# A change to a kernel

A Trainium2 kernel in Tile. Each change is traced through the code before it is run; then its result is given, and at the end why.

## The inputs

From the reference program:

~~~python
D_MODEL = 1024
BATCH = 1
SEQ = 256
DEPTH = 4
N_MIXERS = 3
NORM_EPS = 1e-6
HG_HEADS = 8
HG_DK = D_MODEL // HG_HEADS
HG_DV = D_MODEL // HG_HEADS
HG_HK = HG_HEADS * HG_DK
HG_HV = HG_HEADS * HG_DV
HG_CHUNK = 16
FOX_HEADS = 16
FOX_DH = D_MODEL // FOX_HEADS
FOX_BLOCK = 128
SSM_DI = 2 * D_MODEL
SSM_HEADDIM = 64
SSM_HEADS = SSM_DI // SSM_HEADDIM
SSM_GROUPS = 8
SSM_STATE = 128
SSM_CONV = 4
SSM_CHUNK = 64
SSM_CONV_DIM = SSM_DI + 2 * SSM_GROUPS * SSM_STATE
SSM_IN = 2 * SSM_DI + 2 * SSM_GROUPS * SSM_STATE + SSM_HEADS
PEER_HEADS = 8
PEER_NKEYS = 128
PEER_EXPERTS = PEER_NKEYS * PEER_NKEYS
PEER_DKEY = 256
PEER_HALF = PEER_DKEY // 2
PEER_TOPK = 16
PEER_TOKEN_BLOCK = 128
N_HGRN = (DEPTH + 2) // 3
N_FOX = (DEPTH + 1) // 3
N_SSM = DEPTH // 3
kernel_name = 'hgrn2_fox_ssd_peer_interleaved_trunk'
_drawn_inputs = setup_inputs
def setup_inputs(seed: int = 0) -> dict:
    key = jax.random.key(seed)
    k = jax.random.split(key, 24)
    f32 = jnp.float32
    def nrm(i, shape, scale):
        return jax.random.normal(k[i], shape, f32) * scale
    dsc = D_MODEL ** -0.5
    dt0 = jnp.exp(jax.random.uniform(k[15], (N_SSM, SSM_HEADS), f32, math.log(1e-3), math.log(1e-1)))
    return {
        'x': nrm(0, (BATCH, SEQ, D_MODEL), 1.0),
        'norm_mix': 1.0 + nrm(1, (DEPTH, D_MODEL), 0.02),
        'norm_ffn': 1.0 + nrm(2, (DEPTH, D_MODEL), 0.02),
        'norm_final': 1.0 + nrm(3, (D_MODEL,), 0.02),
        'hgrn_lb_logits': nrm(4, (DEPTH, HG_HK), 0.5),
        'hgrn_w_in': nrm(5, (N_HGRN, D_MODEL, 2 * HG_HK + 2 * HG_HV), dsc),
        'hgrn_gnorm': 1.0 + nrm(6, (N_HGRN, HG_DV), 0.02),
        'hgrn_w_out': nrm(7, (N_HGRN, HG_HV, D_MODEL), HG_HV ** -0.5),
        'fox_w_in': nrm(8, (N_FOX, D_MODEL, 3 * D_MODEL + FOX_HEADS), dsc),
        'fox_b_f': jax.random.uniform(k[9], (N_FOX, FOX_HEADS), f32, 1.0, 6.0),
        'fox_w_out': nrm(10, (N_FOX, D_MODEL, D_MODEL), dsc),
        'ssm_w_in': nrm(11, (N_SSM, D_MODEL, SSM_IN), dsc),
        'ssm_conv_w': nrm(12, (N_SSM, SSM_CONV, SSM_CONV_DIM), SSM_CONV ** -0.5),
        'ssm_conv_b': nrm(13, (N_SSM, SSM_CONV_DIM), 0.02),
        'ssm_dt_bias': dt0 + jnp.log(-jnp.expm1(-dt0)),
        'ssm_a_log': jnp.log(jax.random.uniform(k[14], (N_SSM, SSM_HEADS), f32, 1.0, 16.0)),
        'ssm_d': 1.0 + nrm(16, (N_SSM, SSM_HEADS), 0.1),
        'ssm_gnorm': 1.0 + nrm(17, (N_SSM, SSM_DI), 0.02),
        'ssm_w_out': nrm(18, (N_SSM, SSM_DI, D_MODEL), SSM_DI ** -0.5),
        'peer_w_q': nrm(19, (DEPTH, D_MODEL, PEER_HEADS * PEER_DKEY), dsc),
        'peer_keys': nrm(20, (DEPTH, PEER_HEADS, 2, PEER_NKEYS, PEER_HALF), PEER_HALF ** -0.5),
        'peer_u': nrm(21, (DEPTH, PEER_EXPERTS, D_MODEL), dsc),
        'peer_v': nrm(22, (DEPTH, PEER_EXPERTS, D_MODEL), 0.05),
    }
def setup_inputs(seed=0):
    import zlib
    import numpy as np
    out = dict(_drawn_inputs(seed))
    spreads = {}
    factors = {'norm_ffn': 7.294, 'norm_final': 3.001, 'hgrn_gnorm': 2.963, 'ssm_gnorm': 3.658}
    for name, (base, spread) in spreads.items():
        noise = np.random.default_rng([zlib.crc32(name.encode()), seed]).standard_normal(out[name].shape)
        drawn = base * np.exp(spread * noise) if base else spread * noise
        out[name] = __import__('jax').numpy.asarray(drawn.astype(out[name].dtype))
    for name, factor in factors.items():
        out[name] = (out[name] * factor).astype(out[name].dtype)
    return out
~~~

## The kernel

This version passes the check below. Parts that the changes do not touch are left out, as marked.

~~~python
from contextlib import ExitStack
from itertools import chain
import numpy as np
import concourse.bass as bass
import concourse.tile as tile
from concourse import mybir
from concourse._compat import with_exitstack
F32 = mybir.dt.float32
BF16 = mybir.dt.bfloat16
I32 = mybir.dt.int32
U32 = mybir.dt.uint32
U8 = mybir.dt.uint8
AF = mybir.ActivationFunctionType
OP = mybir.AluOpType
AX = mybir.AxisListType
P = 128
T = 256
D = 1024
DC = D // P
DEPTH = 4
EPS = 1e-6
UNIT = 2048
HALF = UNIT // 2
TOPK = 16
NQ = TOPK // 2
NGB = 7
# ... lines 27 to 37 stand in the diff
SPAN = 56
MOST = ((3.6, 2), (3.5, 2), (2.8, 2), (3.4, 2), (99, 0), (99, 0), (2.8, 2), (2.8, 2))
CONST = {}
def _constants():
    p = np.arange(P)[:, None]
    f = np.arange(P)[None, :]
    chunk_f = f // 32
    tri = (p <= f)
    tri256 = (p <= np.arange(256)[None, :])
    mid = chunk_f * 32 + 15
    rb = []
    rb.append(tri.astype(np.float32))
    rb.append(tri.astype(np.float32) - (p <= mid))
    cols = np.concatenate([np.arange(0, 32), np.arange(64, 96)])[None, :]
    rb.append(((p > cols) & (p < (cols // 32 + 1) * 32)).astype(np.float32))
    cols = np.arange(0, 64)[None, :]
    rb.append(((p > cols) & (p < 64)).astype(np.float32))
    cols = np.concatenate([np.arange(32, 64), np.arange(96, 128)])[None, :]
    rb.append(((p <= cols) & (p >= (cols // 32) * 32)).astype(np.float32))
# ... lines 57 to 66 stand in the diff
    off, arrs = 0, []
    for name, a in parts:
        a = np.ascontiguousarray(a.astype(np.float32))
# ... lines 70 to 76 stand in the diff
    a = w.reshape(c // 4, 4, P, n // 512, 512).transpose(3, 0, 2, 1, 4)
    return np.ascontiguousarray(a).reshape((n // 512) * (c // 4), P, UNIT)
def _out_units(w):
    k, n = w.shape
    c = k // P
    a = w.reshape(c // 4, 4, P, n // 512, 512).transpose(0, 3, 2, 1, 4)
    return np.ascontiguousarray(a).reshape((n // 512) * (c // 4), P, UNIT)
def _cols(v):
    return np.ascontiguousarray(v.reshape(-1, P).T)
def _rows(v):
    r = np.zeros((P, 32), np.float32)
    r[:, :v.shape[0]] = v[None]
    return r
PARAMS = {}
UNITS = {}
def _layout(x, norm_mix, norm_ffn, norm_final, hgrn_lb_logits, hgrn_w_in, hgrn_gnorm, hgrn_w_out,
            fox_w_in, fox_b_f, fox_w_out, ssm_w_in, ssm_conv_w, ssm_conv_b, ssm_dt_bias, ssm_a_log,
            ssm_d, ssm_gnorm, ssm_w_out, peer_w_q, peer_keys, peer_u, peer_v):
    a = {}
    a["x"] = np.ascontiguousarray(x.reshape(2, P, D))
    a["last"] = np.ascontiguousarray(norm_final[None])
    def cols(w, *cuts):
        return np.concatenate([w[:, c * 512:(c + 1) * 512] for c in cuts], axis=1)
    for j in range(2):
        a[f"hg{j}"] = np.concatenate([_in_units(cols(hgrn_w_in[j], 2, 3, 0, 1, 4, 5, 6, 7)), _out_units(hgrn_w_out[j])])
    w = fox_w_in[0]
    a["fox"] = np.concatenate([_in_units(cols(w, 4, 5, 0, 2, 1, 3)), _out_units(fox_w_out[0])])
    w2 = ssm_w_in[0]
    a["ssm"] = np.concatenate([_in_units(cols(w2, 8, 10, 4, 5, 9, 11, 6, 7, 0, 1, 2, 3)), _out_units(ssm_w_out[0])])
    for i in range(DEPTH):
        a["wq%d" % i] = _in_units(peer_w_q[i])
    def small(m):
        m = np.concatenate([m, np.zeros((m.shape[0], 32 - m.shape[1]), m.dtype)], axis=1)
# ... lines 110 to 122 stand in the diff
    off = 0
    for name, arr in parts:
# ... lines 125 to 131 stand in the diff
@with_exitstack
def trunk(ctx: ExitStack, tc: tile.TileContext, d: dict, out: bass.AP):
    nc = tc.nc
    SB = bass.MemoryType.PSUM
    cpool = ctx.enter_context(tc.tile_pool(name="c", bufs=1))
    rawp = ctx.enter_context(tc.tile_pool(name="raw", bufs=NRAW))
    wk2 = ctx.enter_context(tc.tile_pool(name="wk2", bufs=2))
    psp = ctx.enter_context(tc.tile_pool(name="ps", bufs=4, space=SB))
    pjp = ctx.enter_context(tc.tile_pool(name="pj", bufs=2, space=SB))
    accp = ctx.enter_context(tc.tile_pool(name="acc", bufs=2, space=SB))
    ctx.enter_context(tc.manual_schedule())
    ncst = sum(n for _, n in CONST.values())
    npar = sum(n for _, n in PARAMS.values())
# ... lines 145 to 151 stand in the diff
    for name, n in sizes:
        at_[name] = arena[:, o_:o_ + n]
        o_ += n
    HB = [at_["h0"], at_["h1"]]
# ... lines 156 to 164 stand in the diff
            def f(o, *a, **k):
                dve[0] += 0.17 + 0.00102 * max([o.free_size()] + [i.free_size() for i in a if hasattr(i, "free_size")])
                return getattr(nc.vector, name)(o, *a, **k)
            return f
    vec = Vector()
    tm = vec.tensor_tensor
    stt = vec.scalar_tensor_tensor
    ghosts = (AF.Copy, AF.Identity, AF.Square, AF.Tanh)
    table = [None]
    def act(o, i, f, **k):
        if f not in ghosts:
            table[0] = f
        nc.scalar.activation(o, i, f, **k)
    def C(name):
        o, n = CONST[name]
        return cst[:, o:o + n]
    def PR(name):
# ... lines 182 to 192 stand in the diff
        pe[0] += max(0.27, 0.0017 * m.free_size())
        nc.tensor.matmul(o, w, m, start=start, stop=stop)
# ... lines 195 to 198 left out
    def hidden(s):
        return HB[(s - 1) % 2 if s else 0][:, 0:D]
    def spare_of(s):
        return HB[s % 2 if s else 1]
    def middle(kind):
        at = [len(EARLY[kind]) * UNIT]
        most = MIX - len(LATE[kind]) * UNIT
        def al(n):
            o = at[0]
            at[0] += n
            assert at[0] <= most, (kind, at[0], most)
            return mix[:, o:o + n]
        return al
    def outer(kind, t):
        at = [0 if t else MIX - len(LATE[kind]) * UNIT]
        most = len(EARLY[kind]) * UNIT if t else MIX
        def al(n):
            o = at[0]
            at[0] += n
            assert at[0] <= most, (kind, at[0], most)
            return mix[:, o:o + n]
# ... lines 220 to 226 stand in the diff
        else:
            return None
        return mix[:, o:o + UNIT]
# ... lines 230 to 233 left out
    for l in range(DEPTH):
        nm = ("hg%d" % (l // 3), "fox", "ssm", "hg%d" % (l // 3))[l]
        n = UNITS[KIND[l] if KIND[l] != "ssd" else "ssm"]
        for t in range(2):
# ... lines 238 to 244 stand in the diff
    asked = {("early", 0), ("soon", 0), ("late", 0), ("next", 0)}
    for u in range(28, len(stream)):
        t, l, i, where = places[u]
        if where is not None and not t:
            k = KIND[l]
            token = ("early" if i in EARLY[k] else "soon" if i in SOON[k] else "next" if i in NEXT[k] else "late"), l
            if token not in asked:
                asked.add(token)
                order.append(token)
        order.append(u)
    over = set()
    order.reverse()
    raws = {}
    pos = [0, 0]
    def loads():
        while order:
            u = order[-1]
            if u == "rest":
                nc.sync.dma_start(cst, d["const"])
                nc.sync.dma_start(par, d["par"])
            elif u == "keys":
                nc.sync.dma_start(keys, d["keys"][0].rearrange("p (g k) -> p g k", g=16))
# ... lines 267 to 279 left out
                    r = rawp.tile([P, UNIT], F32, name="raw")
# ... lines 281 to 305 left out
    def out_project(nm, yT, acc):
        n = len(yT)
        for g in range(n // 4):
            for e in range(2):
                if g == 0:
                    acc.append(pjp.tile([P, 512], F32, name="pj"))
# ... lines 312 to 315 left out
    later = deferred.append
# ... lines 317 to 327 left out
    class Plan:
# ... lines 329 to 343 left out
        def run(self, most, ahead):
            units = sorted(self.units, key=lambda u: u[0])
            units.reverse()
            for n in range(max(self.slots) + 1):
# ... lines 348 to 350 left out
                def due(m):
# ... lines 352 to 368 left out
    def turned(src, use, n=4):
        b = bank().rearrange("p (c t) -> p c t", c=4)
        for c in range(n):
            turn(b[:, c], src[:, c * P:(c + 1) * P])
        later(lambda: use(b))
    def normed(h, t, acc, row, xn, alone=False):
# ... lines 375 to 379 left out
        def add(e):
            if not alone:
                tm(h[:, es[e]], acc[e], h[:, es[e]], op=OP.add)
            elif e:
                vec.tensor_copy(h[:, es[e]], acc[e])
            else:
                nc.scalar.copy(h[:, es[e]], acc[e])
# ... lines 387 to 394 left out
        def scale():
            vec.reciprocal(r, r)
            for e in range(2):
# ... lines 398 to 405 left out
                else:
                    vec.tensor_scalar(xn[:, es[e]], h[:, es[e]], r, None, op0=OP.mult)
        def weighed(q, b):
            c = slice(4 * q, 4 * q + 4)
            tm(xT[:, c], b, weights[:, 8 * row + 4 * q:8 * row + 4 * q + 4].unsqueeze(2).to_broadcast([P, 4, P]), op=OP.mult)
        both = [lambda e=e: square(e) for e in range(2)]
        if last and t:
            both.insert(0, lambda: act(spare, eps, AF.Sqrt))
            for e in range(2):
                both.insert(2 + 2 * e, lambda e=e: tm(row[:, es[e]], src[e], row[:, es[e]], op=OP.mult))
            both.insert(3, lambda: vec.tensor_scalar(st[:, 3:4], st[:, 0:1], 1.0 / D, EPS, op0=OP.mult, op1=OP.add))
        elif acc is not None:
            adds = [lambda e=e: add(e) for e in range(2)]
            if alone:
                yield from slot(lambda: deferred.extend(adds))
# ... lines 421 to 424 left out
        yield from slot(lambda: deferred.extend(both))
        for f in (root, scale):
            yield from slot(lambda: later(f))
        if not last:
            yield from slot(*(lambda q=q: turned(xn[:, es[q]], lambda b: weighed(q, b)) for q in range(2)))
# ... lines 430 to 436 stand in the diff
        S = S.rearrange("p (h v) -> p h v", h=8)
        LB, OMLB = SG, LF
# ... lines 439 to 441 left out
        AT = al(D).rearrange("p (h t) -> p h t", h=8)
        V, KD = al(D), al(D)
        QE = KD.rearrange("p (h v) -> p h v", h=8)
        Y = [LF[:, q * 512:(q + 1) * 512] for q in range(2)]
        yT = K.rearrange("p (c t) -> p c t", c=8)
        ms = wk2.tile([P, 2, 4], F32, name="ms")
        rb = C("rb")
# ... lines 449 to 460 stand in the diff
            vec.tensor_reduce(w[:, :, 5:6], w[:, :, 0:4], axis=AX.X, op=OP.add)
            vec.tensor_reduce(w[:, :, 6:7], w[:, :, 1:l + 1], axis=AX.X, op=OP.add)
            vec.reciprocal(w[:, :, 5:6], w[:, :, 5:6])
            tm(w[:, :, 7:8], w[:, :, 6:7], w[:, :, 5:6], op=OP.mult)
            for q in range(2):
                b = bank()
                for k in range(4):
                    mm(b[:, k * P:(k + 1) * P], w[:, q * 4 + k, 7:8].to_broadcast([P, P]), ident, True, True)
                nc.scalar.copy(LB[:, sl[q]], b)
                act(OMLB[:, sl[q]], b, AF.Identity, scale=-1.0, bias=1.0)
        def blank():
            nc.gpsimd.memset(AT.rearrange("p h t -> p (h t)"), 0.0)
        def forget(g):
            act(K[:, sl[g]], ub.pop("f%d" % g), AF.Sigmoid)
        def bounded(g):
            if j:
                tm(K[:, sl[g]], K[:, sl[g]], OMLB[:, sl[g]], op=OP.mult)
                tm(K[:, sl[g]], K[:, sl[g]], LB[:, sl[g]], op=OP.add)
        def logs():
            act(LF, K, AF.Ln)
        def inputs():
            vec.tensor_scalar(K, K, -1.0, 1.0, op0=OP.mult, op1=OP.add)
# ... lines 483 to 500 left out
        def keys_turn(q):
            def factors(bk):
                tm(KM, bk, EI, op=OP.mult)
                for i, c in ((0, 0), (1, 2)):
                    tm(KX[:, :, i * 32:i * 32 + 32], bk[:, :, c * 32:c * 32 + 32],
                       E4[:, :, 256 + i * 32:256 + i * 32 + 32], op=OP.mult)
                tm(KX[:, :, 64:128], bk[:, :, 0:64], E4[:, :, 320:384], op=OP.mult)
            turned(K[:, sl[q]], factors)
        def queries_factors(q):
            qt = QT[:, q * 4:q * 4 + 4]
            tm(QM, qt, E4[:, :, P:2 * P], op=OP.mult)
            for i, c in ((0, 0), (1, 2)):
                tm(QX[:, :, i * 32:i * 32 + 32], qt[:, :, c * 32 + 32:c * 32 + 64],
                   E4[:, :, 384 + i * 32:384 + i * 32 + 32], op=OP.mult)
            tm(QX[:, :, 64:128], qt[:, :, 64:128], E4[:, :, 448:512], op=OP.mult)
            if t == 1:
                tm(QE[:, q * 4:q * 4 + 4], qt, E4[:, :, 0:P], op=OP.mult)
        def intra(q):
            ba = bank().rearrange("p (h n) -> p h n", h=4)
            for k in range(4):
                mm(ba[:, k], KM[:, k], QM[:, k], True, True)
                for i, c in ((0, 0), (1, 2)):
# ... lines 523 to 529 stand in the diff
                hs = slice((q * 4 + k) * P, (q * 4 + k + 1) * P)
                mm(b[:, k * P:(k + 1) * P], KD[:, hs], V[:, hs], True, True)
            later(lambda: nc.scalar.copy(S[:, q * 4:q * 4 + 4], b.rearrange("p (h v) -> p h v", h=4)))
        def heads_out(q):
            b = ob[q] = bank()
            for k in range(4):
                hh = q * 4 + k
                hs = slice(hh * P, (hh + 1) * P)
                o = b[:, k * P:(k + 1) * P]
                mm(o, AT[:, hh], V[:, hs], True, t == 0)
                if t:
                    mm(o, QE[:, hh], S[:, hh], False, True)
            later(lambda: act(TM, b, AF.Square))
        def heads_mean(q):
            vec.tensor_reduce(ms[:, q], TM.rearrange("p (h n) -> p h n", h=4), axis=AX.X, op=OP.add)
            act(ms[:, q], ms[:, q], AF.Sqrt, scale=1.0 / P, bias=eps)
        def heads_scale(q):
            vec.reciprocal(ms[:, q], ms[:, q])
            tm(Y[q].rearrange("p (h n) -> p h n", h=4), ob.pop(q).rearrange("p (h n) -> p h n", h=4),
               ms[:, q].unsqueeze(2).to_broadcast([P, 4, P]), op=OP.mult)
        def gates(g):
            sg, b = SG[:, sl[g]], ub.pop("g%d" % g)
            act(sg, b, AF.Tanh, scale=0.5)
            gate_in[g] = b
        def gated(g):
# ... lines 555 to 564 stand in the diff
            p.at(14, free, ("soon", l))
        p.halves(range(16), project(nm, ub, ["f0", "f1", "q0", "q1", "v0", "v1", "g0", "g1"]))
        p.at(0, bounds)
# ... lines 568 to 611 left out
    def log1p_exp(z, w):
# ... lines 613 to 615 left out
        vec.tensor_scalar(w[1], w[0], 2.0, None, op0=OP.add)
        vec.reciprocal(w[1], w[1])
        tm(w[0], w[0], w[1], op=OP.mult)
        tm(w[1], w[0], w[0], op=OP.mult)
        yield
        vec.tensor_scalar(w[2], w[1], 1.0 / 17, None, op0=OP.mult)
        for k in range(7, 0, -1):
            if k == 3:
                yield
            stt(w[2], w[2], 1.0 / (2 * k + 1), w[1], op0=OP.add, op1=OP.mult)
        yield
        stt(w[2], w[2], 1.0, w[0], op0=OP.add, op1=OP.mult)
    def small_proj(w_, bias, use, mem):
        z, *w = (mem[:, i * 32:i * 32 + 32] for i in range(4))
        wv = w_.rearrange("p (c n) -> p c n", c=DC)
        def first():
            b = bank()
            for c in range(DC):
                mm(b[:, 0:32], xT[:, c], wv[:, c], c == 0, c == DC - 1)
            later(lambda: tm(z, b[:, 0:32], PR(bias), op=OP.add))
        def steps():
            yield from log1p_exp(z, w)
            use(z, w[2])
            yield
        return first, steps()
# ... lines 641 to 646 stand in the diff
        al = outer("fox", t)
        if t:
            V.append(al(D))
            KT.append(al(D))
        KT = [k.rearrange("p (b t) -> p b t", b=8) for k in KT]
        QT = al(8 * P).rearrange("p (b t) -> p b t", b=8)
        SC = [al(512).rearrange("p (i s) -> p i s", i=2) for _ in range(4)]
# ... lines 654 to 656 left out
        nk = 1 + t
        ub, sts, acc = {}, {}, []
        def forget(z, w):
            lf = LF[:, t]
            vec.tensor_scalar(lf, z, 0.0, -1.0, op0=OP.min, op1=OP.mult)
            stt(lf, w, 2.0, lf, op0=OP.mult, op1=OP.add)
        gate = small_proj(wf, "bf", forget, gmem)
        def values(g):
            nc.scalar.copy(V[t][:, g * 512:(g + 1) * 512], ub.pop("v%d" % g))
        def queries(g):
            act(TM[0], ub.pop("q%d" % g), AF.Copy, scale=0.125)
        def queries_turn(g):
            turned(TM[0], lambda b: nc.scalar.copy(QT[:, 4 * g:4 * g + 4], b))
        def keys_(g):
            nc.scalar.copy(TM[1], ub.pop("k%d" % g))
        def keys_turn(g):
            turned(TM[1], lambda b: nc.scalar.copy(KT[t][:, 4 * g:4 * g + 4], b))
        def scores(j):
            bs = [bank() for _ in range(2)]
            for i, b in enumerate(bs):
                hh = 2 * j + i
                if t == 0:
                    mm(b[:, 0:P], LF[:, 0, hh:hh + 1].to_broadcast([P, P]), tri, True, False)
                else:
                    mm(b[:, 0:T], LF[:, 0, hh:hh + 1].to_broadcast([P, P]), tri256, True, False)
                    mm(b[:, P:T], LF[:, 1, hh:hh + 1].to_broadcast([P, P]), tri, False, False)
            for i, b in enumerate(bs):
                ps = slice(i * 64, i * 64 + 64)
                for s in range(nk):
                    mm(b[:, s * P:(s + 1) * P], QT[ps, j], KT[s][ps, j], False, s == nk - 1)
            later(lambda: shares(j, bs))
        def shares(j, bs):
# ... lines 689 to 695 stand in the diff
        def scaled(j):
            st, sc = sts.pop(j), SC[j % 4][:, :, 0:nk * P]
            vec.reciprocal(st[:, 2:4], st[:, 2:4])
            for i in range(2):
                vec.tensor_scalar(sc[:, i], sc[:, i], st[:, 2 + i:3 + i], None, op0=OP.mult)
        def scores_turn(j):
            sc = SC[j % 4]
            b = bank().rearrange("p (i s t) -> p i s t", i=2, s=2)
            for i in range(2):
                for s in range(nk):
                    turn(b[:, i, s], sc[:, i, s * P:(s + 1) * P])
            later(lambda: nc.scalar.copy(PT[j % 2][:, :, 0:nk], b[:, :, 0:nk]))
        def out_heads(j):
            b = bank()
            for s in range(nk):
                for i in range(2):
                    hs = slice((2 * j + i) * 64, (2 * j + i + 1) * 64)
                    mm(b[i * 64:i * 64 + 64, 0:P], V[s][:, hs], PT[j % 2][:, i, s], s == 0, s == nk - 1)
            later(lambda: nc.scalar.copy(YT[:, j], b[:, 0:P]))
        p = Plan()
        p.halves(range(12), project("fox", ub, ["v0", "v1", "q0", "k0", "q1", "k1"]))
# ... lines 717 to 725 left out
        for j in range(8):
# ... lines 727 to 729 left out
            p.pe(n + 2, scores_turn, j, us=0.3 * nk)
            p.pe(n + 3, out_heads, j, us=0.53 * nk)
        gen = out_project("fox", [YT[:, i] for i in range(8)], acc)
        p.halves([16, 17, 21], gen, False)
        p.halves([22], gen)
        yield from p.run(*MOST[2 * l + t])
        carry["acc"] = acc
    def ssd(l, t, carry):
        al = middle("ssd")
# ... lines 739 to 747 stand in the diff
        UT = al(512)
        BT = al(8 * P).rearrange("p (b t) -> p b t", b=8)
# ... lines 750 to 754 left out
        LM = [al(T).rearrange("p (i s) -> p i s", i=2) for _ in range(3)]
        SM = [al(T).rearrange("p (i s) -> p i s", i=2) for _ in range(2)]
        CB = al(T).rearrange("p (g s) -> p g s", g=2)
        XT = al(16 * P).rearrange("p (b t) -> p b t", b=16)
        BK = YB[:, 0:T].rearrange("p (g s) -> p g s", g=2)
        Z = [m[:, 0:4].rearrange("p b t -> p (b t)") for m in (BT, CT)] + [u[:, 0:512] for u in UF]
        cw, cb = cwb[:, 0:128].rearrange("p (b w) -> p b w", w=4), cwb[:, 128:160]
        sd, sg = PR("sd"), PR("sg")
        ub, gate_in, sums, acc = {}, {}, {}, []
# ... lines 764 to 772 stand in the diff
            stt(DT, w, 2.0, DT, op0=OP.mult, op1=OP.add)
            stt(DA, DT, -1.0, ea, op0=OP.mult, op1=OP.mult)
        gate = small_proj(wdt, "dtb", steps, RR)
        def suffix():
            b = bank()
            mm(b[:, 0:32], tri if t else after, DA, True, True)
            later(lambda: act(suf, b[:, 0:32], AF.Exp))
# ... lines 780 to 786 left out
        def evac(k):
            nc.scalar.copy(UT, ub.pop(k))
        def evac_turn(k):
            u, c = U[k % 2], slice(col(k), col(k) + 4)
            later(lambda: vec.tensor_copy(u[:, :, 0:3], HALO[:, c]))
            turned(UT, lambda b: nc.scalar.copy(u[:, :, 3:131], b))
# ... lines 793 to 799 left out
        def taps(k, half):
# ... lines 801 to 905 left out
        heads = [13 + q for q in range(8)] + [15 + q for q in range(8, 16)]
        for j in range(4):
# ... lines 908 to 912 left out
            else:
                n = heads[4 * j + 3] + 1
# ... lines 915 to 917 left out
        for q, n in enumerate(heads):
# ... lines 919 to 931 left out
        gen2 = out_project("ssm", [XT[:, i] for i in range(16)], acc)
        for n in range(62, 78):
# ... lines 934 to 940 stand in the diff
        QB = spare_of(s)[:, 0:512]
# ... lines 942 to 956 stand in the diff
            b = pjp.tile([P, 512], F32, name="pj")
            ws = [raws[pos[1] // 4 + i][0].rearrange("p (k n) -> p k n", k=4) for i in range(2)]
            for hh in range(2):
                e, c = slice(hh * 256, hh * 256 + 256), slice(2 * hh, 2 * hh + 2)
                for k in range(DC):
                    mm(b[:, e], xT[:, k], ws[k // 4][:, k % 4, e], k == 0, k == DC - 1)
                yield from slot(lambda: later(lambda: nc.scalar.copy(QB[:, e], b[:, e])))
                yield from slot(lambda: turned(QB[:, e], lambda b: nc.scalar.copy(QT[:, c], b[:, 0:2]), n=2))
                sb = bank()
                for i in range(2):
                    mm(sb[:, i * P:(i + 1) * P], QT[:, 2 * hh + i], keys[:, 2 * hh + i], True, True)
                yield from slot(lambda: later(lambda: nc.scalar.copy(SS[:, hh], sb[:, 0:256].rearrange("p (c k) -> p c k", c=2))))
                scored.add((s, hh))
            for _ in range(8):
                quarter("wq%d" % l, lambda w: None)
        if not s:
            yield from alone()
# ... lines 974 to 976 left out
        for i, g in enumerate(gs):
            p.at(2 * i + 1, evac, g)
            p.pe(2 * i + 2, turns, g)
# ... lines 980 to 986 stand in the diff
            r = slice(8 * k, 8 * k + 8)
            for dv, di, src in chains:
                vec.max(dv[:, r], src)
            yield
            for dv, di, src in chains:
                vec.max_index(di[:, r], dv[:, r], src)
            yield
            if k == 0:
# ... lines 995 to 1005 stand in the diff
        af = wk2.tile([P, 2, TOPK], F32, name="af", bufs=1)
        cs = wk2.tile([P, TOPK * TOPK], F32, name="cs", bufs=1)
        eq = cs.bitcast(BF16).rearrange("p (c k j) -> p c k j", c=2, k=TOPK)
        cs = cs.rearrange("p (a b) -> p a b", a=TOPK)
        ix = wk2.tile([P, 2, NQ], I32, name="ix", bufs=4)
        gs = wk2.tile([P, 2, 2, NQ], F32, name="gs", bufs=4)
        gt = wk2.tile([P, 4], F32, name="gt")
        ig = wk2.tile([P, 2, TOPK], F32, name="ig")
# ... lines 1014 to 1016 left out
        def sums(n):
            o = cs[:, 0:n, 0:n] if n == TOPK else cs.rearrange("p a b -> p (a b)")[:, 0:n * n].rearrange("p (a b) -> p a b", a=n)
            tm(o, sv[:, 0, 0:n].unsqueeze(2).to_broadcast([P, n, n]), sv[:, 1, 0:n][:, None, :].to_broadcast([P, n, n]),
               op=OP.add)
# ... lines 1021 to 1037 left out
        if (s, hh) == (0, 0):
# ... lines 1039 to 1052 left out
            got[s, hh] = ix, gs, 4
# ... lines 1054 to 1060 left out
            vec.tensor_copy(sf[:, :, b], si[:, :, b])
            many = sums(TOPK)
# ... lines 1063 to 1066 left out
            act(ig[:, 1], ts, AF.Exp, bias=m, accum_out=z)
            parts(b, 4)
            yield from chosen(b, TOPK)
            for o, g, i, j in places:
                vec.tensor_copy(ix[o, g, 4:8], igv[i, 0, 4:8, j])
            vec.reciprocal(r, z)
            vec.tensor_scalar(ig[:, 1], ig[:, 1], r, None, op0=OP.mult)
# ... lines 1074 to 1081 stand in the diff
            parts(slice(0, TOPK), 4)
            vec.tensor_scalar(m, ts[:, 0:1], -1.0, None, op0=OP.mult)
            act(ig[:, 1], ts, AF.Exp, bias=m, accum_out=z)
            yield
            yield from chosen(slice(0, TOPK), TOPK)
            vec.reciprocal(r, z)
            vec.tensor_scalar(ig[:, 1], ig[:, 1], r, None, op0=OP.mult)
            yield
            for o, g, i, j in places:
                vec.tensor_copy(gs[o, g], igv[i, :, :, j])
# ... lines 1092 to 1107 stand in the diff
        for g in range(2):
            for e in range(2):
                b = bank()
                for c in range(4):
                    for j in range(2):
                        mm(b[j * 64:j * 64 + 64, c * P:(c + 1) * P], xT[:, 4 * e + c, g * 64:g * 64 + 64], ident, True, True)
                todo.append((XR[:, g, e * 512:(e + 1) * 512], b))
        return todo
    pairs = [(s, hh, q) for s, hh in heads for q in range(NQ)]
# ... lines 1117 to 1119 left out
    LAST = 2 * NQ * 8 * (STAGES - 1)
    END = [GB[(LAST + k) % NGB] for k in range(NGB)] + [mix[:, o:o + 2 * D] for o in range(3 * D, MIX - 2 * D + 1, 2 * D)]
    def buffer(n):
        return GB[n % NGB] if n < LAST else END[(n - LAST) % len(END)]
    def fetch(n):
        (s, hh, q), g = pairs[n // 2], n % 2
        nc.gpsimd.indirect_dma_start(buffer(n), None, d["uv"],
                                     bass.IndirectOffsetOnAxis(ap=got[s, hh][0][:, g, q:q + 1], axis=0))
    def known(i):
        s, hh, _ = pairs[i]
        return got[s, hh][2] if (s, hh) in got else 0
    def fetches(n):
        while sent[0] < 2 * len(pairs) and pairs[sent[0] // 2][2] < known(sent[0] // 2):
# ... lines 1133 to 1138 left out
    def dot(i, g):
        if g == 0:
            acts[i] = wk2.tile([P, 2, 2], F32, name="dots", bufs=4)
        u = buffer(2 * i + g)[:, 0:D]
        stt(u, u, 1.0, XR[:, g], op0=OP.mult, op1=OP.mult, accum_out=acts[i][:, 0, g:g + 1])
# ... lines 1144 to 1147 left out
        accs[s] = [accp.tile([P, 512], F32, name="acc") for _ in range(2)]
        for e in range(2):
            nc.tensor.matmul(accs[s][e], ident, hidden(s)[:, e * 512:(e + 1) * 512], start=True, stop=False)
# ... lines 1151 to 1157 stand in the diff
        s, hh, q = pairs[i]
        a = acts.pop(i)
        act(a[:, 1], a[:, 0], AF.Gelu)
        if i not in diags:
            gated_diagonals(i)
        dg = diags.pop(i)
        for g in range(2):
            act(dg[:, g], dg[:, g], AF.Copy, scale=a[:, 1, g:g + 1])
        if s and hh == 0 and q == 0:
# ... lines 1167 to 1169 left out
        for e in range(2):
            for g in range(2):
                v = buffer(2 * i + g)[:, D + e * 512:D + (e + 1) * 512]
                nc.tensor.matmul(accs[s][e][g * 64:g * 64 + 64], dg[:, g], v, start=False,
                                 stop=hh == 7 and q == NQ - 1)
        if i + 1 < len(pairs) and known(i + 1) > pairs[i + 1][2]:
            gated_diagonals(i + 1)
    mixers = {"hg": hgrn, "fox": fox, "ssd": ssd}
    def ready(s, acc):
        l, t = s // 2, s % 2
# ... lines 1180 to 1187 stand in the diff
        yield from mixers[KIND[l]](l, t, carry)
        if t and l + 1 < DEPTH:
# ... lines 1190 to 1192 left out
        norm = normed(h, t, carry["acc"], DEPTH + l, xn)
        if lone[0]:
            for _ in range(2):
                yield next(norm)
            for f in carry["late"]:
# ... lines 1198 to 1200 left out
            deferred.clear()
            warm(1, accp.tile([P, 512], F32, name="acc"), zeros)
# ... lines 1203 to 1205 left out
        yield from norm
        yield from queries(s)
        if t and l + 1 < DEPTH:
            free(("next", l + 1))
    def side(s):
        if s + 1 < STAGES:
            yield from ready(s + 1, accs.pop(s - 1) if s else None)
        else:
            nc.sync.dma_start(mix[:, 0:D], d["last"].to_broadcast([P, D]))
            yield from normed(hidden(s + 1), 0, accs.pop(s - 1), mix[:, 0:D], mix[:, D:2 * D], alone=True)
# ... lines 1216 to 1218 left out
    zeros = GB[4][:, 0:512]
    nc.vector.memset(zeros, 0.0)
    warm(3, accp.tile([P, 512], F32, name="acc"), zeros)
    act(spare, eps, AF.Sqrt)
    first = ready(0, None)
    for _ in range(2):
        next(first)
# ... lines 1226 to 1232 stand in the diff
    lone[0] = False
    while (0, 0) not in got:
        route_steps(1, 1)
    for o, b in repeated():
        nc.scalar.copy(o, b)
    while routed[0] < 1:
        route_steps(1, 1)
    begin(0)
    nc.sync.dma_start(hidden(1), d["x"][1])
    while (0, 1) not in scored:
        next(first)
    next(first)
    for s in range(STAGES):
        work = side(s) if s else chain(first, side(0))
        state = {"open": False, "done": False, "pe": 0.0, "dve": 0.0, "cost": 0.0, "slot": 0}
        def products_(force=False):
# ... lines 1249 to 1253 left out
            state["done"] = r is work
            state["open"] = r is None
# ... lines 1256 to 1263 left out
        for i in range(64 * s, 64 * s + 64):
            new, end = i % 64 == 0 and s > 0, i % 64 == 63 and s + 1 < STAGES
            fetches(i)
            dot(i, 0)
            if end:
                for o, b in x[:2]:
                    nc.scalar.copy(o, b)
# ... lines 1271 to 1274 left out
            spread(i)
            if end:
# ... lines 1277 to 1287 stand in the diff
                x = repeated()
            if table[0] is not AF.Gelu:
# ... lines 1290 to 1293 left out
    for _ in normed(None, 1, accs.pop(STAGES - 1), mix[:, 0:D], mix[:, 2 * D:3 * D]):
        pass
def kernel(**inputs):
    import concourse.bacc as bacc
    from concourse.bass_utils import run_bass_kernel_spmd
    arrays = _layout(**{k: np.asarray(v) for k, v in inputs.items()})
    nc = bacc.Bacc("TRN2", target_bir_lowering=False, num_devices=1, dynamic_dma_scratch_size=2048)
    aps = {k: nc.dram_tensor("in_" + k, a.shape, mybir.dt.from_np(a.dtype), kind="ExternalInput").ap()
           for k, a in arrays.items()}
    out = nc.dram_tensor("out_0", (T, D), F32, kind="ExternalOutput").ap()
# ... lines 1304 to 1306 left out
    return r.results[0]["out_0"].reshape(1, T, D)
~~~

## The check

Each version is built for the chip and then run in the instruction-level simulator with its race detector on. The run must end, and the outputs must be finite and agree with the reference within bounds. A version can fail by a data race, a semaphore race, a deadlock, NaN or inf, wrong values, a read of memory that it has not written, or a refusal by the build. The simulator fills memory that was never written with NaN and refuses most reads of bytes that still belong to an earlier tile. Tile gives a tile its slot at its first write; tiles of one tag take their slots in the order in which the code first writes them, while other ready work may be reordered; a deadlock over slots is found when the kernel is built.

## Change 1, to the kernel above

~~~diff
--- before.py
+++ after.py
@@ -27,11 +27,11 @@
 NRAW = 2
 STAGES = 2 * DEPTH
 KIND = ("hg", "fox", "ssd", "hg")
-EARLY = {"hg": (0, 2, 4, 5, 8, 12, 16), "fox": (0, 4, 8, 2, 10, 6), "ssd": (0, 4, 8, 6, 29, 16)}
+EARLY = {"hg": (0, 2, 4, 5, 8, 12, 16, 10), "fox": (0, 4, 8, 2, 10, 6, 15), "ssd": (0, 4, 8, 6, 29, 16, 21)}
 LATE = {"hg": (25, 19, 21, 23, 27), "fox": (17, 19, 21, 12, 14), "ssd": (33, 35, 37, 39, 26)}
 SOON = {"hg": (19, 21), "fox": (), "ssd": ()}
 NEXT = {"hg": (), "fox": (12, 14), "ssd": (26,)}
-MIDDLE = {"hg": D + P, "fox": 64 + 2 * D + P + T, "ssd": 64 + 192 + 32 + 2 * D + 96 + T + T}
+MIDDLE = {"hg": D, "fox": 64 + 2 * D + P + T + 2 * T, "ssd": 64 + 192 + 32 + 2 * D + 96 + T + T}
 TURN = 8 * 131
 MIX = max((len(EARLY[k]) + len(LATE[k])) * UNIT + MIDDLE[k] for k in MIDDLE)
 SIDE = (100, 100, 100, 100, 100, 100, 100, 1.8)
@@ -57,10 +57,8 @@
     cols = np.arange(64, 128)[None, :]
     rb.append(((p <= cols) & (p >= 64)).astype(np.float32))
     parts = [
-        ("tri256", tri256),
-        ("neg256", np.concatenate([np.zeros((P, P)), np.where(tri.T, 0.0, -1e30)], axis=1)),
+        ("rb", np.concatenate(rb, axis=1)),
         ("after", (p > f)),
-        ("rb", np.concatenate(rb, axis=1)),
         ("iota", np.broadcast_to(np.arange(TOPK)[None, :], (P, TOPK))),
         ("mean128", np.full((P, 1), 1.0 / 128)),
     ]
@@ -70,7 +68,9 @@
         CONST[name] = (off, a.shape[1])
         off += a.shape[1]
         arrs.append(a)
-    return np.ascontiguousarray(np.concatenate(arrs, axis=1))
+    wide = [tri256, np.zeros((P, P)), np.where(tri.T, 0.0, -1e30)]
+    return (np.ascontiguousarray(np.concatenate(arrs, axis=1)),
+            np.ascontiguousarray(np.concatenate(wide, axis=1).astype(np.float32)))
 def _in_units(w):
     k, n = w.shape
     c = k // P
@@ -110,13 +110,11 @@
         return np.ascontiguousarray(m.reshape(DC, P, 32).transpose(1, 0, 2)).reshape(P, DC * 32)
     a["keys"] = np.ascontiguousarray(peer_keys.transpose(0, 4, 1, 2, 3)).reshape(DEPTH, P, UNIT)
     a["uv"] = np.concatenate([peer_u.reshape(-1, D), peer_v.reshape(-1, D)], axis=1)
-    a["gn"] = np.ascontiguousarray(hgrn_gnorm)
     a["wf"], a["wdt"] = small(w[:, 3072:3088]), small(w2[:, 6144:6176])
     parts = [
         ("lbl", np.ascontiguousarray(hgrn_lb_logits.reshape(DEPTH, 8, P).transpose(2, 1, 0)).reshape(P, 32)),
-        ("bf", _rows(fox_b_f[0])), ("dtb", _rows(ssm_dt_bias[0])), ("alog", _rows(ssm_a_log[0])),
-        ("cw", np.ascontiguousarray(ssm_conv_w[0].reshape(4, 32, P).transpose(2, 1, 0)).reshape(P, 128)),
-        ("cb", _cols(ssm_conv_b[0])), ("sg", _cols(ssm_gnorm[0])),
+        ("bf", _rows(fox_b_f[0])), ("dtb", _rows(ssm_dt_bias[0])),
+        ("gn", np.ascontiguousarray(hgrn_gnorm.T)), ("sg", _cols(ssm_gnorm[0])),
         ("sd", _cols(np.repeat(ssm_d[0], 64))),
     ]
     a["first"] = np.concatenate([np.eye(P, dtype=np.float32)] + [_cols(v) for v in (*norm_mix, *norm_ffn)], axis=1)
@@ -125,7 +123,10 @@
         PARAMS[name] = (off, arr.shape[1])
         off += arr.shape[1]
     a["par"] = np.ascontiguousarray(np.concatenate([q for _, q in parts], axis=1))
-    a["const"] = _constants()
+    a["const"], a["wide"] = _constants()
+    a["taps"] = np.ascontiguousarray(np.concatenate(
+        [np.ascontiguousarray(ssm_conv_w[0].reshape(4, 32, P).transpose(2, 1, 0)).reshape(P, 128), _cols(ssm_conv_b[0]),
+         _rows(ssm_a_log[0])], axis=1))
     for name in ("hg0", "fox", "ssm"):
         UNITS[name[:3].rstrip("0")] = a[name].shape[0]
     return a
@@ -145,7 +146,7 @@
     cst = cpool.tile([P, ncst], F32, name="cst")
     par = cpool.tile([P, npar], F32, name="par")
     fst = cpool.tile([P, P + 8 * 2 * DEPTH], F32, name="fst")
-    sizes = (("h0", TURN), ("h1", TURN), ("xT", D), ("XR", 2 * D), ("keys", UNIT), ("SS", 2048), ("mix", MIX),
+    sizes = (("h0", TURN), ("h1", TURN), ("xT", D), ("XR", 2 * D), ("keys", UNIT), ("SS", 1024), ("mix", MIX),
              ("gb", NGB * 2 * D))
     arena = cpool.tile([P, sum(n for _, n in sizes)], F32, name="arena")
     at_, o_ = {}, 0
@@ -156,9 +157,11 @@
     xT = at_["xT"].rearrange("p (c t) -> p c t", c=DC)
     XR = at_["XR"].rearrange("p (g n) -> p g n", g=2)
     keys = at_["keys"].rearrange("p (g k) -> p g k", g=16)
-    SS = at_["SS"].rearrange("p (h c k) -> p h c k", h=8, c=2)
+    SS = at_["SS"].rearrange("p (h c k) -> p h c k", h=4, c=2)
     GB = [at_["gb"][:, i * 2 * D:(i + 1) * 2 * D] for i in range(NGB)]
     mix = at_["mix"]
+    spot = mix[:, 7 * UNIT:8 * UNIT]
+    S0 = spot[:, 0:HALF].rearrange("p (h c k) -> p h c k", h=4, c=2)
     dve = [0.0]
     class Vector:
         def __getattr__(self, name):
@@ -182,11 +185,11 @@
         o, n = PARAMS[name]
         return par[:, o:o + n]
     ident, weights = fst[:, 0:P], fst[:, P:]
-    tri256, after = C("tri256"), C("after")
-    tri = tri256[:, 0:P]
+    after = C("after")
+    tri = C("rb")[:, 0:P]
     eps = cpool.tile([P, 1], F32, name="eps")
     spare = cpool.tile([P, 1], F32, name="spare")
-    trimask = cpool.tile([P, 4, P], U8, name="trimask")
+    trimask = cpool.tile([P, P], U8, name="trimask")
     m64 = cpool.tile([P, 64], F32, name="m64")
     pe = [0.0]
     def mm(o, w, m, start, stop):
@@ -220,7 +223,7 @@
         return al
     def place(l, i):
         kind = KIND[l]
-        if i in EARLY[kind]:
+        if i in EARLY[kind] and (l or i != EARLY[kind][7]):
             o = EARLY[kind].index(i) * UNIT
         elif i in LATE[kind]:
             o = MIX - (len(LATE[kind]) - LATE[kind].index(i)) * UNIT
@@ -238,7 +241,7 @@
             stream += [(nm, i) for i in range(n)]
             stream += [("wq%d" % l, i) for i in range(8)]
             places += [(t, l, i, place(l, i)) for i in range(n + 8)]
-    homes = {1: GB[0], 3: GB[1], 6: GB[2], 7: GB[3], 9: GB[5], 10: GB[6], 11: at_["SS"], 13: at_["XR"], 17: GB[0],
+    homes = {1: GB[0], 3: GB[1], 6: GB[2], 7: GB[3], 9: GB[5], 10: GB[6], 11: spot, 13: at_["XR"], 17: GB[0],
              18: GB[1], 20: GB[2], 22: GB[6]}
     order = [0, 1, 2, "rest", 3, 4, 5, 6, 7, 8, 9, 10, 11, 12, 13, 14, 15, 16, 17, 18, 20, 22, "keys", "factors", 19, 21,
              24, "heads", 23, 25, "states", 26, 27]
@@ -430,7 +433,7 @@
     def hgrn(l, t, carry):
         j = l // 3
         al = middle("hg")
-        K, S, gn = carry["xn"], al(D), al(P)
+        K, S = carry["xn"], al(D)
         al = outer("hg", t)
         LF, SG = al(D), al(D)
         QT = SG.rearrange("p (h t) -> p h t", h=8)
@@ -449,12 +452,10 @@
         ub, ob, gate_in, acc = {}, {}, {}, []
         sl = [slice(g * 512, (g + 1) * 512) for g in range(2)]
         def bounds():
-            if t == 0:
-                nc.sync.dma_start(gn, d["gn"][j:j + 1].to_broadcast([P, P]))
             if not j:
                 return
             e = PR("lbl").rearrange("p (h l) -> p h l", l=DEPTH)
-            w = wk2.tile([P, 8, 8], F32, name="lbw", bufs=1)
+            w = K[:, 0:64].rearrange("p (a b) -> p a b", a=8)
             vec.tensor_reduce(w[:, :, 4:5], e, axis=AX.X, op=OP.max)
             tm(w[:, :, 0:4], e, w[:, :, 4:5].to_broadcast([P, 8, 4]), op=OP.subtract)
             act(w[:, :, 0:4], w[:, :, 0:4], AF.Exp)
@@ -523,7 +524,7 @@
                     mm(ba[c * 32:c * 32 + 32, k, c * 32 + 32:c * 32 + 64], KX[:, k, i * 32:i * 32 + 32],
                        QX[:, k, i * 32:i * 32 + 32], True, True)
                 mm(ba[0:64, k, 64:128], KX[:, k, 64:128], QX[:, k, 64:128], True, True)
-            later(lambda: vec.copy_predicated(AT[:, q * 4:q * 4 + 4], trimask, ba))
+            later(lambda: vec.copy_predicated(AT[:, q * 4:q * 4 + 4], trimask[:, None, :].to_broadcast([P, 4, P]), ba))
         def state(q):
             b = bank()
             for k in range(4):
@@ -555,10 +556,8 @@
             sg = SG[:, sl[g]]
             stt(sg, sg, 1.0, gate_in.pop(g), op0=OP.add, op1=OP.mult)
             stt(Y[g], Y[g], 0.5, SG[:, sl[g]], op0=OP.mult, op1=OP.mult)
-            y4 = Y[g].rearrange("p (h n) -> p h n", h=4)
-            tm(y4, y4, gn[:, None, :].to_broadcast([P, 4, P]), op=OP.mult)
         def heads_turn(q):
-            turned(Y[q], lambda b: nc.scalar.copy(yT[:, 4 * q:4 * q + 4], b))
+            turned(Y[q], lambda b: act(yT[:, 4 * q:4 * q + 4], b, AF.Copy, scale=PR("gn")[:, j:j + 1]))
         p = Plan()
         nm = "hg%d" % j
         if l and not t:
@@ -641,6 +640,7 @@
     def fox(l, t, carry):
         al = middle("fox")
         wf = al(T)
+        tri256, neg256 = al(T), al(T)
         LF = al(64).rearrange("p (t n) -> p t n", t=2)
         KT, V = [al(D)], [al(D)]
         gmem = al(P)
@@ -689,7 +689,7 @@
             sc = SC[j % 4][:, :, 0:nk * P]
             st = sts[j] = wk2.tile([P, 4], F32, name="fst", bufs=4)
             for i, b in enumerate(bs):
-                tm(sc[:, i], b[:, 0:nk * P], C("neg256")[:, T - nk * P:T], op=OP.add)
+                tm(sc[:, i], b[:, 0:nk * P], neg256[:, T - nk * P:T], op=OP.add)
             vec.tensor_reduce(st[:, 0:2], sc, axis=AX.X, op=OP.max, negate=True)
             for i in range(2):
                 act(sc[:, i], sc[:, i], AF.Exp, bias=st[:, i:i + 1], accum_out=st[:, 2 + i:3 + i])
@@ -739,9 +739,8 @@
         UF = spare_of(2 * l + t)
         UF = [UF[:, i * 4 * 131:(i + 1) * 4 * 131] for i in range(2)]
         U = [u.rearrange("p (b t) -> p b t", b=4) for u in UF]
-        wdt, RR = al(T), al(T)
-        DT, DA = al(32), al(32)
-        cwb, ea, suf = al(160), al(32), al(32)
+        wdt, cwb, ea, RR = al(T), al(160), al(32), al(T)
+        DT, DA, suf = al(32), al(32), al(32)
         HALO = al(96).rearrange("p (b w) -> p b w", w=3)
         S = al(2 * D)
         al = outer("ssd", t)
@@ -764,9 +763,8 @@
         def setup():
             if t:
                 return
-            vec.tensor_scalar(cwb[:, 0:128], PR("cw"), 0.5, None, op0=OP.mult)
-            vec.tensor_scalar(cwb[:, 128:160], PR("cb"), 0.5, None, op0=OP.mult)
-            act(ea, PR("alog"), AF.Exp)
+            vec.tensor_scalar(cwb, cwb, 0.5, None, op0=OP.mult)
+            act(ea, ea, AF.Exp)
             vec.memset(HALO, 0.0)
         def steps(z, w):
             vec.tensor_scalar(DT, z, 0.0, None, op0=OP.max)
@@ -934,7 +932,9 @@
             p.half(n // 2, gen2, False)
         yield from p.run(*MOST[2 * l + t])
         carry["acc"] = acc
-    scored, got, routed = set(), {}, [0]
+    scored, got, routed, tops, over_tops = set(), {}, [0], {}, set()
+    def raw(s, hh):
+        return (S0 if s == 0 and hh > 3 else SS)[:, hh % 4]
     def queries(s):
         l = s // 2
         ub = {}
@@ -942,15 +942,22 @@
         QT = spare_of(s)[:, 512:D].rearrange("p (g t) -> p g t", g=4)
         def evac(g):
             nc.scalar.copy(QB, ub.pop(g))
+        due = []
         def turns(g):
             turned(QB, lambda b: nc.scalar.copy(QT, b))
+            due.append(g)
+        def free_for(g):
+            r, h = (s - 1, 2 * g + 4) if g < 2 else (s, 2 * g - 4)
+            return not s or all((r, h + i) in over_tops for i in range(2))
         def score(g):
-            assert s == 0 or routed[0] > 8 * (s - 1) + 2 * g + 1, (s, g, routed)
+            assert free_for(g), (s, g)
+            due.clear()
             b = bank()
             for i in range(4):
                 mm(b[:, i * P:(i + 1) * P], QT[:, i], keys[:, 4 * g + i], True, True)
             def use():
-                nc.scalar.copy(SS[:, 2 * g:2 * g + 2], b.rearrange("p (h c k) -> p h c k", h=2, c=2))
+                to = SS if s or g < 2 else S0
+                nc.scalar.copy(to[:, 2 * (g % 2):2 * (g % 2) + 2], b.rearrange("p (h c k) -> p h c k", h=2, c=2))
                 scored.update((s, 2 * g + i) for i in range(2))
             later(use)
         def alone():
@@ -980,7 +987,7 @@
             p.pe(2 * i + 3, score, g, us=1.05)
         for n, _ in enumerate(p.run(*MOST[s])):
             yield
-            while n % 2 and s and routed[0] < min(8 * s, 8 * s - 6 + len([1 for k in scored if k[0] == s])):
+            while n % 2 and due and not free_for(due[0]):
                 yield "wait"
     def top16(chains):
         for k in range(2):
@@ -995,11 +1002,19 @@
                 for dv, di, src in chains:
                     vec.match_replace(src, dv[:, r], src, -3.0e38)
                 yield
+    def tops_of(s, hh):
+        sv = wk2.tile([P, 2, TOPK], F32, name="sv", bufs=3)
+        sf = wk2.tile([P, 2, TOPK], F32, name="sf", bufs=3)
+        si = wk2.tile([P, 2, TOPK], U32, name="si", bufs=1)
+        tops[s, hh] = sv, sf, si
+        if (s, hh) == (0, 0):
+            return
+        yield from top16([(sv[:, c], si[:, c], raw(s, hh)[:, c]) for c in range(2)])
+        vec.tensor_copy(sf, si)
+        over_tops.add((s, hh))
     def route(s, hh):
         l = s // 2
-        sv = wk2.tile([P, 2, TOPK], F32, name="sv")
-        si = wk2.tile([P, 2, TOPK], U32, name="si", bufs=1)
-        sf = wk2.tile([P, 2, TOPK], F32, name="sf", bufs=1)
+        sv, sf, si = tops.pop((s, hh))
         ts = wk2.tile([P, TOPK], F32, name="ts")
         ti = wk2.tile([P, TOPK], U32, name="ti", bufs=1)
         ab = wk2.tile([P, 2, TOPK], U32, name="ab", bufs=1)
@@ -1074,8 +1089,6 @@
             for o, g, i, j in places:
                 vec.tensor_copy(gs[o, g, 1], igv[i, 1, :, j])
         else:
-            yield from top16([(sv[:, c], si[:, c], SS[:, hh, c]) for c in range(2)])
-            vec.tensor_copy(sf, si)
             every = sums(TOPK)
             yield
             yield from top16([(ts, ti, every)])
@@ -1092,16 +1105,26 @@
             vec.tensor_copy(ix, gs[:, :, 0])
         got[s, hh] = ix, gs, NQ
     heads = [(s, hh) for s in range(STAGES) for hh in range(8)]
-    cur = [None]
+    cur = [None, None]
+    jobs = []
+    for s_ in range(STAGES):
+        todo = [(f, s_, hh) for hh in range(8) for f in (tops_of, route)]
+        if s_:
+            todo[0:8] = [(f, s_, hh) for f in (tops_of, route) for hh in range(4)]
+        jobs += todo
+    jobs.reverse()
     def route_steps(n, limit):
-        while n > 0 and routed[0] < min(limit, len(heads)):
+        while n > 0 and (cur[0] or jobs):
             if cur[0] is None:
-                if heads[routed[0]] not in scored:
+                f, s, hh = jobs[-1]
+                if f is tops_of and (s, hh) not in scored or f is route and routed[0] >= limit:
                     return
-                cur[0] = route(*heads[routed[0]])
+                jobs.pop()
+                cur[0] = f(s, hh)
+                cur[1] = f
             if next(cur[0], cur) is cur:
                 cur[0] = None
-                routed[0] += 1
+                routed[0] += cur[1] is route
             n -= 1
     def repeated():
         todo = []
@@ -1151,7 +1174,7 @@
     diags = {}
     def gated_diagonals(i):
         s, hh, q = pairs[i]
-        dg = diags[i] = wk2.tile([P, 2, 64], F32, name="dg", bufs=4)
+        dg = diags[i] = wk2.tile([P, 2, 64], F32, name="dg", bufs=3)
         for g in range(2):
             act(dg[:, g], m64, AF.Copy, scale=got[s, hh][1][:, g, 1, q:q + 1])
     def spread(i):
@@ -1180,8 +1203,9 @@
         h, xn = hidden(s), spare_of(s)[:, 0:D]
         carry = {"xn": xn}
         if not t and KIND[l] != "hg":
-            name = {"fox": "wf", "ssd": "wdt"}[KIND[l]]
-            nc.sync.dma_start(middle(KIND[l])(T), d[name])
+            al = middle(KIND[l])
+            for name, n in {"fox": (("wf", T), ("wide", 2 * T)), "ssd": (("wdt", T), ("taps", 192))}[KIND[l]]:
+                nc.sync.dma_start(al(n), d[name])
         yield from normed(h, t, acc, l, xn, alone=True)
         if s and t == 0:
             nc.sync.dma_start(keys, d["keys"][l].rearrange("p (g k) -> p g k", g=16))
@@ -1226,7 +1250,7 @@
     loads()
     for _ in range(6):
         next(first)
-    nc.vector.tensor_copy(trimask, tri[:, None, :].to_broadcast([P, 4, P]))
+    nc.vector.tensor_copy(trimask, tri)
     tm(m64, ident[:, 0:64], ident[:, 64:P], op=OP.add)
     while (0, 0) not in scored:
         next(first)
@@ -1277,11 +1301,12 @@
                 (_, b), (o, c) = x[2:]
                 nc.scalar.copy(x[2][0], b)
                 vec.tensor_copy(o, c)
-            route_steps(3 if i > 3 else 5, i // 8 + 3)
+            route_steps(5 if i < 4 else 4 if i % 64 > 47 else 3, i // 8 + 3)
             others()
             products_()
             if i % 64 == 62 and s + 1 < STAGES:
                 while not state["done"]:
+                    route_steps(1, i // 8 + 3)
                     others()
                     products_(True)
                 others()
~~~

### Trace

1. The hunks, in order.
 - EARLY gains a unit per kind, and MIDDLE changes for "hg" and "fox" (`mix` layout).
 - `_constants` drops tri256/neg256 from `cst`; they become `a["wide"]`.
 - `gn` moves into `par`; cw/cb/alog move into `a["taps"]`.
 - `SS` halves to 4 heads; `spot`/`S0` sit in `mix` at 7*UNIT.
 - `trimask` becomes [P, P]; `place` skips index 7 at layer 0; `homes[11]` becomes `spot`.
 - hgrn: no `gn` tile, `lbw` becomes a view of K, the norm weight is applied in `heads_turn`.
 - fox: `tri256, neg256` come from `mix`. ssd: allocation order and `setup` change.
 - queries: `free_for`, `due`, `raw`. Routing splits into `tops_of` and `route`, with tags sv (3), sf (3), si (1).
 - `jobs` replaces the `routed` index in `route_steps`. `dg` bufs goes from 4 to 3.
 - `ready` loads "wide" and "taps"; the main loop changes its routing rates.

2. Does `mix` still fit its parts? hg: (8+5)*2048 + 1024 = 27648. fox: (7+5)*2048 + 64+2048+128+256+512 = 27584. ssd: (7+5)*2048 + 2944 = 27520. MIX is 27648. hg's middle now allocates only S after the xn alias, which is D, and fox's adds 512 for two T slices, so the assertions in `middle` hold.

3. Does the space hold? In bytes per partition the arena is 4*(2096+1024+2048+2048+1024+27648+14336) = 200896, and raw is 2*8192 = 16384. Constants with 32-byte padding: cst 657 floats -> 2656, par 130 floats -> 544, fst 768, trimask 128, m64 256, eps and spare 64. That is 221696. The printed wk2 tags come to about 5312 (dg 1536, cs 1024, gs 512, sv 384, sf 384, the rest small). The total is near 227008 against 229376 - 2048 = 227328. Compared with before, arena +3584, cst -2048, par -736, trimask -384, lbw -256, sv +128, sf +256, dg -512: net +32. About 320 bytes remain for tags in omitted lines, such as the one in `normed`. No overflow can be shown, though the margin is thin.

4. Are wide and taps laid out as their readers expect? `wide` is tri256 (256), zeros (128), the mask (128). `ready` calls al(T) for wf, then al(2*T); fox takes `wf = al(T)`, then `tri256, neg256 = al(T), al(T)`. The bytes match, and `neg256[:, T - nk * P:T]` gives the mask for nk=1 and both halves for nk=2. For ssd, taps is 128+32+32 = 192, and `wdt, cwb, ea` are T, 160, 32 in that order. `setup` multiplies all 160 by 0.5 and exponentiates `ea`, as before. Closed.

5. Is folding the gnorm into the transposed copy right? `yT[:, c]` holds head c with the value channel on partitions. `gn` is `hgrn_gnorm.T`, [128, 2], and column j is a [P, 1] scale, which the Trainium skill's ScalarE page allows as a per-partition pointer scale. The result equals the former product by channel. `trimask[:, None, :].to_broadcast` has the same element count as `ba`. Closed.

6. Does `w = K[:, 0:64]` destroy live data? K is `carry["xn"]`; its transposes were emitted by `normed` before `p.at(0, bounds)`, and `forget` writes K only later. The reads of w end at the `mm` with `w[:, q * 4 + k, 7:8]`. Closed by that order.

7. Can `S0` be overwritten early? `spot` is mix[14336:16384]. Unit 10 of layer 0 has no early place, by `(l or i != EARLY[kind][7])`. hg's middle starts at 8*UNIT, after `spot`. fox's middle starts at 7*UNIT and is loaded in stage 2's `ready`, after stage 1's scores, which require `(0, 4..7)` in `over_tops` for g < 2. Closed by `free_for`. The halved `SS` reuse is also guarded: for g >= 2 it requires tops (s, 2g-4) and the next.

8. Routing: in what order do the jobs run? For s >= 1 the line `todo[0:8] = [(f, s_, hh) for f in (tops_of, route) for hh in range(4)]` yields tops 0, tops 1, tops 2, tops 3, route 0, route 1, route 2, route 3, then tops 4, route 4 and so on. `jobs.reverse()` with `jobs.pop()` preserves it, and `cur[0]` runs one generator to its end before the next starts. Stage 0 alternates: tops 0, route 0, tops 1, route 1.

9. How many `sv` tiles are alive? Each `tops_of` takes one `sv` and one `sf` of tags with `bufs=3`; `vec.max(dv[:, r], src)` is the first write of sv. The last reads come in `route`: `sums` reads `sv[:, 0, 0:n]` and `sv[:, 1, 0:n]`, and it is called as `every = sums(TOPK)`. In stage 0 at most one tile is alive, so nothing happens there.

10. Stage 1 by hand. route(0, 7) has been emitted in full, so its tiles can be released. tops(1,0) takes one slot, tops(1,1) a second, tops(1,2) a third. tops(1,3) first writes its sv with `vec.max`, which needs a free slot. The oldest tile is the sv of (1,0). Its last reader is `sums` in route(1,0), which the job list emits only after tops(1,3) has finished. Both the waiting `vec.max` and the `tensor_tensor` of `sums` are VectorE instructions, and the kernel enters `tc.manual_schedule()`.

11. Could route(1,0) come first by any path? `route_steps` pops only `jobs[-1]`, and `cur[0]` must finish before another pop. The limit test only delays a route; it never reorders. Python cannot emit route(1,0) before tops(1,3).

12. Could the scheduler move the readers of sv(1,0) ahead? Only if ready VectorE work may overtake the blocked `vec.max`. The code keeps its own emission order through `deferred`, slots and cost counters under `manual_schedule`, which points to each engine's order being the code's. In that order an instruction blocked on VectorE cannot be passed by a later one. With that order the slot wait closes a cycle: `vec.max` of (1,3) waits for the release of (1,0), and that release waits for a VectorE instruction behind it. `sf`, also three deep, has the same count against its readers in `chosen`.

13. `si` with one buffer: outside (0,0) its last printed use is `vec.tensor_copy(sf, si)` inside the same `tops_of`, so the next tile can follow. Closed.

14. `dg` with three: `gated_diagonals(i + 1)` runs after pair i's products are emitted, so at most two are alive in the printed code. Closed. The new wait `while n % 2 and due and not free_for(due[0])` yields "wait" while `route_steps` advances tops; the end loop calls `route_steps(1, ...)` too, so the emission itself does not spin.

15. Weighing. The layout, constants, norm and SS reuse close. The one fault is four tops held ahead of their routes with three sv and sf slots, met in every stage from 1 on and found when the slots are assigned. It would escape only if scheduling were allowed to hoist route(1,0). The thin space margin is the lesser risk. The forecast is a deadlock over slots at build.

Verdict before the run: it deadlocks (chance of passing: 8 in 100).

### Result

The version deadlocked.

~~~text
DeadlockException: Deadlock detected!
Tile sv_2553 (needed by I-2556, InstMax from kernel.py::170) is waiting for a slot of tag 'sv' (without tag= or offset=, a tile's tag is its name) of pool 'wk2' (bufs=3); all of that tag's slots are held by sv_2405, sv_2443, sv_2516.
If the tiles on a line above must be live at the same time, raise bufs= for their tag or give some of them another tag.
  line 1329, in kernel: with tile.TileContext(nc) as tc:
~~~

## Trying a fix

Steps 9 to 12 found this. The message's sv_2553, needed by I-2556 (InstMax), is tops (1, 3); holders sv_2405, sv_2443 and sv_2516 belong to heads 0 to 2. Four `sv` and `sf` slots are required; one `ig` slot pays half, preserving the early tops that release `SS`.

~~~diff
--- before.py
+++ after.py
@@ -1004,6 +1004,6 @@
                 yield
     def tops_of(s, hh):
-        sv = wk2.tile([P, 2, TOPK], F32, name="sv", bufs=3)
-        sf = wk2.tile([P, 2, TOPK], F32, name="sf", bufs=3)
+        sv = wk2.tile([P, 2, TOPK], F32, name="sv", bufs=4)
+        sf = wk2.tile([P, 2, TOPK], F32, name="sf", bufs=4)
         si = wk2.tile([P, 2, TOPK], U32, name="si", bufs=1)
         tops[s, hh] = sv, sf, si
@@ -1026,5 +1026,5 @@
         gs = wk2.tile([P, 2, 2, NQ], F32, name="gs", bufs=4)
         gt = wk2.tile([P, 4], F32, name="gt")
-        ig = wk2.tile([P, 2, TOPK], F32, name="ig")
+        ig = wk2.tile([P, 2, TOPK], F32, name="ig", bufs=1)
         m, z, r = (gt[:, i:i + 1] for i in range(3))
         igv = ig.rearrange("p c (q j) -> p c q j", j=2)
~~~

Four tops now have four slots for each of `sv` and `sf`; head 4 starts after routes 0 to 3. The two extra tiles cost 256 bytes per partition and `ig` returns 128, leaving about 192 of the trace's 320 for left-out tags. Routes never overlap, so one `ig` should close no cycle. The remaining risks are the space total and the parity test before `assert free_for(g)`, which this deadlock could have hidden. Chance of passing: 85 in 100.

The patched version was refused by the build.

~~~text
ValueError: Not enough space for pool "wk2" with 5.375 kb per partition, max_allocated=0 in MemoryType.SB. There was 5.34375 kb per partition left
  Pool allocated at kernel.py:139
  line 1330, in kernel: trunk(tc, aps, out)
~~~

### A second try, on top of the first

The first patch fell short on space; whether it cures the slot deadlock remains untested, because the pool could not be placed. The message asks 5.375 kb for `wk2`, 5504 bytes per partition, while 5.34375 kb, 5472 bytes, was left: 32 too many. The printed tags, with `sv` and `sf` at four and `ig` at one, come to 5440, so left-out tags likely take 64 and the trace's 320 spare bytes were too hopeful. A repair must return at least 32 bytes without removing a tops slot. `ts` holds 16 floats, 64 bytes, twice by the pool's `bufs=2`. It is used inside `route` alone, and one route is emitted to its end before the next begins, so a single slot suffices and returns 64 bytes.

~~~diff
--- before.py
+++ after.py
@@ -1016,5 +1016,5 @@
         l = s // 2
         sv, sf, si = tops.pop((s, hh))
-        ts = wk2.tile([P, TOPK], F32, name="ts")
+        ts = wk2.tile([P, TOPK], F32, name="ts", bufs=1)
         ti = wk2.tile([P, TOPK], U32, name="ti", bufs=1)
         ab = wk2.tile([P, 2, TOPK], U32, name="ab", bufs=1)
~~~

The pool falls from 5504 to 5440 bytes per partition, 32 below the 5472 available. The next route's first write of `ts` waits only for readers emitted earlier, on VectorE and ScalarE, so no slot cycle should arise. Four `sv` and four `sf` slots still cover the four early tops. What remains is a fault hidden behind the deadlock, chiefly `assert free_for(g)` or the reuse of `SS`, which the build has not yet exercised fully. Chance of passing: 86 in 100.

The patched version passed the check.

The run shows that four slots each for `sv` and `sf` are enough and that the pool fits; it tested the hunks together, not on a chip. The message named `sv` alone, so the need for a fourth `sf` slot rests on the job order and on the left-out lines of `chosen`. The patch cures the fault and gives up the second `ig` and `ts` slots. "trace's 320": 96 were spare; the left-out 64, a guess, explains part, and 160 lie outside `wk2`. "could have hidden": `assert free_for(g)` ran before the deadlock, found leaving the `TileContext`.

## Why change 1 failed

The deciding rule comes from the code and the behaviour of Tile: under `tc.manual_schedule()` each engine keeps its instructions in code order, so a write that waits for a slot can never start if the reads that would free that slot come behind it on its engine. Here those reads are VectorE instructions of a route emitted after the fourth `tops_of`, so `sv` needs four slots. Before the change each route took its own `sv` and read it before the next began. The refused build adds a second rule: raised slots must fit the bytes left for the pool.

On a chip. The build stops while the instructions are being ordered, so no program exists and nothing reaches a chip.

The trace in hindsight. Steps 8 to 12 decided it, and the build bears them out. Step 12's claim on instruction order was hedged; the result settles that no reordering rescued the cycle. Two points rested on left-out lines: that `sums` is the last reader of `sv`, and that `chosen` reads `sf`. The recounted sums agree for `mix`, 27648, 27584 and 27520, for the arena, 200896, and for the printed wk2 tags, 5312. Step 3's 320 spare bytes did not hold. The refused build shows 5472 bytes left for wk2, and the failing version needed 5376, so 96 were spare. The margin was thinner than that step weighed it, and it decided the first try. The patched version keeps the `S0` reuse, `dg` with three buffers and the `due` wait, so those doubts are settled for the check.

To carry over. When a change splits one job into a producer and a consumer and reorders them, count, for each tag passed between them, the most tiles that are written and not yet past their last read, and compare that count with `bufs`. Where it is larger, ask whether the read that frees a slot can run while the write waits; if it stands behind the write in the order of one engine, it cannot. Before raising `bufs`, find the bytes that pay for it.
